# A change to a kernel

A Trainium2 kernel in raw Bass. Each change is traced through the code before it is run; then its result is given, and at the end why.

## The inputs

From the reference program:

~~~python
D_MODEL = 1024
BATCH = 1
SEQ = 256
DEPTH = 2
CHUNK = 64
N_MEM = 256
EPS = 1e-6
MEM_HEADS = 4
MEM_HEAD_DIM = 64
MEM_WIDTH = MEM_HEADS * MEM_HEAD_DIM
MAIN_WIDTH = D_MODEL - MEM_WIDTH
GLA_HEADS = 4
GLA_KEY_WIDTH = MAIN_WIDTH // 2
GLA_DK = GLA_KEY_WIDTH // GLA_HEADS
GLA_DV = MAIN_WIDTH // GLA_HEADS
GLA_GATE_RANK = 16
GLA_GATE_TAU = 16.0
FOX_HEADS = 12
FOX_HEAD_DIM = MAIN_WIDTH // FOX_HEADS
FOX_QBLOCK = 128
D_FF = 2816
N_EXPERTS = 8
TOP_K = 2
N_A_LAYERS = DEPTH // 2
N_B_LAYERS = DEPTH - N_A_LAYERS
N_DENSE = (DEPTH + 1) // 2
N_MOE = DEPTH // 2
A_IN_WIDTH = 2 * GLA_KEY_WIDTH + 2 * MAIN_WIDTH + GLA_GATE_RANK + MEM_WIDTH
B_IN_WIDTH = MAIN_WIDTH + MEM_WIDTH
KV_WIDTH = 2 * MAIN_WIDTH + FOX_HEADS
kernel_name = 'hybrid_gla_fox_yoco_moe_encoder'
_drawn_inputs = setup_inputs
def setup_inputs(seed: int = 0) -> dict:
    key = jax.random.key(seed)
    ks = jax.random.split(key, 24)
    f32 = jnp.float32
    def nrm(k, shape, fan_in):
        return jax.random.normal(k, shape, f32) * (fan_in ** -0.5)
    def gain(k, shape):
        return 1.0 + 0.02 * jax.random.normal(k, shape, f32)
    return {
        'x': jax.random.normal(ks[0], (BATCH, SEQ, D_MODEL), f32),
        'mem': jax.random.normal(ks[1], (BATCH, N_MEM, D_MODEL), f32),
        'norm_mix': gain(ks[2], (DEPTH, D_MODEL)),
        'norm_mem': gain(ks[3], (DEPTH, D_MODEL)),
        'norm_ffn': gain(ks[4], (DEPTH, D_MODEL)),
        'norm_kv': gain(ks[5], (D_MODEL,)),
        'norm_final': gain(ks[6], (D_MODEL,)),
        'w_in_a': nrm(ks[7], (N_A_LAYERS, D_MODEL, A_IN_WIDTH), D_MODEL),
        'w_gla_gate2': nrm(ks[8], (N_A_LAYERS, GLA_GATE_RANK, GLA_KEY_WIDTH), GLA_GATE_RANK),
        'b_gla_gate2': 0.01 * jax.random.normal(ks[9], (N_A_LAYERS, GLA_KEY_WIDTH), f32),
        'gla_onorm': gain(ks[10], (N_A_LAYERS, GLA_DV)),
        'w_in_b': nrm(ks[11], (N_B_LAYERS, D_MODEL, B_IN_WIDTH), D_MODEL),
        'w_kv': nrm(ks[12], (D_MODEL, KV_WIDTH), D_MODEL),
        'b_forget': 3.0 + 0.5 * jax.random.normal(ks[13], (FOX_HEADS,), f32),
        'w_mem_kv': nrm(ks[14], (DEPTH, D_MODEL, 2 * MEM_WIDTH), D_MODEL),
        'w_out': nrm(ks[15], (DEPTH, MAIN_WIDTH + MEM_WIDTH, D_MODEL), MAIN_WIDTH + MEM_WIDTH),
        'w_ff_gate': nrm(ks[16], (N_DENSE, D_MODEL, D_FF), D_MODEL),
        'w_ff_up': nrm(ks[17], (N_DENSE, D_MODEL, D_FF), D_MODEL),
        'w_ff_down': nrm(ks[18], (N_DENSE, D_FF, D_MODEL), D_FF),
        'w_router': nrm(ks[19], (N_MOE, D_MODEL, N_EXPERTS), D_MODEL),
        'w_moe_gate': nrm(ks[20], (N_MOE, N_EXPERTS, D_MODEL, D_FF), D_MODEL),
        'w_moe_up': nrm(ks[21], (N_MOE, N_EXPERTS, D_MODEL, D_FF), D_MODEL),
        'w_moe_down': nrm(ks[22], (N_MOE, N_EXPERTS, D_FF, D_MODEL), D_FF),
    }
def setup_inputs(seed=0):
    import zlib
    import numpy as np
    out = dict(_drawn_inputs(seed))
    spreads = {}
    factors = {'norm_mem': 3.531,
     'norm_kv': 3.634,
     'norm_final': 20.676,
     'b_gla_gate2': 13.149,
     'gla_onorm': 3.046,
     'norm_ffn': 2.976}
    for name, (base, spread) in spreads.items():
        noise = np.random.default_rng([zlib.crc32(name.encode()), seed]).standard_normal(out[name].shape)
        drawn = base * np.exp(spread * noise) if base else spread * noise
        out[name] = __import__('jax').numpy.asarray(drawn.astype(out[name].dtype))
    for name, factor in factors.items():
        out[name] = (out[name] * factor).astype(out[name].dtype)
    return out
~~~

## The kernel

This version passes the check below. Parts that the changes do not touch are left out, as marked.

~~~python
import concourse.bass as bass
from concourse import mybir
from contextlib import ExitStack
import numpy as np
F32 = mybir.dt.float32
F32R = mybir.dt.float32r
I32 = mybir.dt.int32
U32 = mybir.dt.uint32
ALU = mybir.AluOpType
ACT = mybir.ActivationFunctionType
AX = mybir.AxisListType.X
P = 128
D = 1024
KC = D // P
S = 256
# ... lines 16 to 26 left out
FC = 256
NF = DFF // FC
NE = 8
CAP = 128
UNIT = 4096
DOWN = 2048
NBODY = 2 * NF
TURNS = NE // 2
GU_SLOTS = (0, 1, 2) * 6 + (0, 1, 0, 2)
GU_PARTS, D_PARTS = 4, 2
NEG = -1e30
def constant_columns():
    at, cols = {}, 0
    for name, n in (("ident", P), ("tri16", P), ("tri", P), ("ones", P), ("levels", LEVELS * P),
                    ("causal", 3 * P), ("slots", 2 * P), ("earlier", NE * NE), ("mhalf", 8)):
        at[name] = (cols, n)
        cols += n
    return at, cols
def constant_table():
    at, cols = constant_columns()
    c = np.zeros((P, cols), np.float32)
# ... lines 48 to 65 left out
def early_jobs():
# ... lines 67 to 80 left out
    names = [f"TK{i}" for i in range(4)] + ["FG", "FK0", "FK1", "FK2", "CC"]
    names += ["FV00", "FV10", "FV01", "FV11", "FQ0", "FQ1", "FQ2", "MQ1"]
# ... lines 83 to 95 left out
        for fc in range(NF):
# ... lines 97 to 101 left out
def program(nc, a, table, out):
    at, ncols = constant_columns()
    ctx = ExitStack()
    with ctx:
# ... lines 106 to 109 left out
        def sem(name):
            if name not in sems:
                sems[name] = ctx.enter_context(nc.semaphore(name))
            return sems[name]
        X, CONST, SMALLS, ROW = 0, 2048, 4096, 4736
        XS, MIXED, HT, EXTRA = 5760, 7808, 9856, 11904
        RAW, SPLIT = 16104, 16104 + 4 * UNIT
# ... lines 117 to 125 left out
        raw = place("raw", RAW, 4 * UNIT).rearrange("p (s n) -> p s n", s=4)
        raw_down = raw[:, 3, :].rearrange("p (s n) -> p s n", s=2)
        arena = place("arena", SPLIT, 4 * UNIT + 2 * DOWN)
        gu_hi, gu_lo = ([place(f"gu_{n_}{i}", SPLIT + (2 * i + j) * UNIT, UNIT, F32R) for i in range(2)]
# ... lines 130 to 134 left out
        over = place("over", SMALLS + 616, 2, I32)
# ... lines 136 to 196 left out
        e_sg, e_h = place("expert_silu", at_, FC), place("expert_h", at_ + FC, FC)
# ... lines 198 to 205 left out
        square = {n: w(2) for n in ("x", "mem", "ffn0", "kv", "ffn1", "final")}
# ... lines 207 to 226 left out
        per, e_fill = [0] * 8, {}
# ... lines 228 to 231 left out
        for k in range(2):
# ... lines 233 to 237 left out
            fills = [n + TURNS * m_ for n, m_ in zip(fills, per)]
# ... lines 239 to 244 left out
        def filled(eng, name):
            b, n = fill[name]
            eng.wait_ge(sem(f"bank{b}_full"), n)
# ... lines 248 to 258 left out
        def e_count(T, u, name, less=0):
            (k, t_), turns = T, 0
            if u < 0:
                u, turns = u + 2, 1
            b, i = e_fill[u, name]
            i += start[k][b] - turns * per[b] - less
            assert i > 0
            return b, t_ * per[b] + i
        def count_filled(eng, count):
            eng.wait_ge(sem(f"bank{count[0]}_full"), count[1])
        def count_read(eng, count):
            eng.wait_ge(sem(f"bank{count[0]}_read"), count[1])
        def e_filled(eng, T, u, name):
            count_filled(eng, e_count(T, u, name))
        def e_read(eng, T, u, name):
            count_read(eng, e_count(T, u, name))
        def e_free(eng, T, u, name):
            count_read(eng, e_count(T, u, name, less=1))
        def e_bank(name):
            return psum[e_fill[0, name][0]]
        def e_full_sem(name):
            return sem(f"bank{e_fill[0, name][0]}_full")
        def e_read_sem(name):
            return sem(f"bank{e_fill[0, name][0]}_read")
        def chunk_done(eng, T, j):
            u, fc = divmod(j, NF)
            if fc == NF - 1:
                e_filled(eng, T, u, "D1")
            else:
                n = T[1] + TURNS * T[0]
                eng.wait_ge(sem("expert_chunks"), n * (2 * (NF - 1)) + ((NF - 1) * u + fc + 1))
        def chunk_no(n, j):
            return n * NBODY + (NF + j)
        def cols(wt, lo, hi):
            return wt.rearrange("(p c) n -> p c n", c=KC)[:, :, lo:hi]
        w_in_a, w_in_b = a["w_in_a"][0], a["w_in_b"][0]
        GLA_UNITS = [
            ("gates", 0, cols(w_in_a, 2304, 2576), "MQ"),
            ("q", 1, cols(w_in_a, 0, 384), "Q1"),
            ("k", 2, cols(w_in_a, 384, 768), "K1"),
            ("mem0", 3, cols(a["w_mem_kv"][0], 0, 512), "VM0"),
            ("v0", 1, cols(w_in_a, 768, 1152), "V10"),
            ("v1", 2, cols(w_in_a, 1152, 1536), "V11"),
            ("mem1", 0, cols(a["w_mem_kv"][1], 0, 512), "VM1"),
            ("r0", 3, cols(w_in_a, 1536, 1920), "R10"),
            ("r1", 1, cols(w_in_a, 1920, 2304), "R11"),
            ("out0a", 2, cols(a["w_out"][0], 0, 512), "WA1"),
# ... lines 306 to 322 stand in the diff
            arrived[name], unit_slot[name] = loaded[s_], s_
        for f_ in range(NF):
            loaded[DENSE_GU[f_]] += 32
            arrived[f"gu{f_}"] = loaded[DENSE_GU[f_]]
        for name, s_, _, _ in FOX_UNITS:
            loaded[s_] += 16
            arrived[name], unit_slot[name] = loaded[s_], s_
        DENSE_DOWN = [16 * (f_ // 2 + 1) for f_ in range(NF)]
        down_loaded = [16 * len(range(s_, NF, 2)) for s_ in range(2)]
        def weights(eng, name):
            s_ = unit_slot[name]
            eng.wait_ge(sem(f"raw{s_}_loaded"), arrived[name])
            src = next(u[2] for u in GLA_UNITS + FOX_UNITS if u[0] == name)
            return piece(raw[:, s_, :], 0, KC, src.shape[2])
        def piece(slot, lo, nc_, n):
            return slot[:, lo:lo + nc_ * n].rearrange("p (c n) -> p c n", c=nc_)
        def gu_arrived(eng, n, j):
            s_ = GU_SLOTS[j]
            eng.wait_ge(sem(f"raw{s_}_loaded"), n * (32 * GU_SLOTS.count(s_)) + (loaded[s_] + 32 * GU_SLOTS[:j + 1].count(s_)))
            return raw[:, s_, :]
        def dense_gu_arrived(eng, fc):
            eng.wait_ge(sem(f"raw{DENSE_GU[fc]}_loaded"), arrived[f"gu{fc}"])
        def down_arrived(eng, n, j):
            s_ = j % 2
            eng.wait_ge(sem(f"down{s_}_loaded"), n * (16 * NF) + (down_loaded[s_] + 16 * (j // 2 + 1)))
            return raw_down[:, s_, :]
        def fox_head_done(eng, h):
            if h % 4 == 3:
                filled(eng, f"FO{h // 4}")
            else:
                eng.wait_ge(sem("fox_heads"), 3 * (h // 4) + h % 4 + 1)
        SMALL = 16 * 16
        def overflow(eng, second_pass):
            eng.wait_ge(sem("overflow_known"), 1)
            most = eng.value_load(over[0:1, 0:1], min_val=0, max_val=S)
            with eng.If(most > CAP):
                second_pass()
        block = ctx.enter_context(nc.Block())
        @block.sync
        def _(sp):
            def unit(name, s_, src):
                n = src.shape[2]
                sp.dma_start(piece(raw[:, s_, :], 0, KC, n), src).then_inc(sem(f"raw{s_}_loaded"), 16)
            def gate_up(s_, wg, wu):
                for i, src in enumerate((wg, wu)):
# ... lines 368 to 373 stand in the diff
                    filled(sp, last[s_])
                unit(name, s_, src)
                last[s_] = job
            wg, wu, wd = a["w_ff_gate"][0], a["w_ff_up"][0], a["w_ff_down"][0]
            for f_ in range(NF):
                s_ = DENSE_GU[f_]
                if f_ < 3:
                    filled(sp, last[s_])
# ... lines 382 to 392 stand in the diff
                    filled(sp, last[s_])
                elif s_ == 3:
                    sp.wait_ge(sem("down_split"), D_PARTS * NF)
                else:
                    was = max(f_ for f_ in range(NF) if DENSE_GU[f_] == s_)
                    sp.wait_ge(sem("gu_split"), GU_PARTS * (was + 1))
                unit(name, s_, src)
                last[s_] = job
            def expert_gate_up(e, j):
                lo = (j % NF) * FC
                gate_up(GU_SLOTS[j], *(a[wt][0, bass.ds(e, 1), :, lo:lo + FC].rearrange("a (p c) n -> (a p) c n", c=KC)
                                       for wt in ("w_moe_gate", "w_moe_up")))
            def expert_down(e, j):
# ... lines 406 to 433 stand in the diff
            experts(0)
            overflow(sp, lambda: experts(1))
            for b in range(TB):
                sp.wait_ge(sem("out_ready"), b + 1)
                sp.dma_start(out[0, b * P:(b + 1) * P, :], xs[:, b, :]).then_inc(sem("stored"), 16)
            sp.wait_ge(sem("stored"), 32)
        @block.scalar
        def _(act):
            act.dma_start(x[:, :, :], a["x"].rearrange("a (b p) d -> p (a b) d", p=P)).then_inc(sem("x_loaded"), 16)
            act.dma_start(mixed[:, :, :], a["mem"].rearrange("a (b p) d -> p (a b) d", p=P)).then_inc(sem("mem_loaded"), 16)
            def evacuate(name, outs_ins):
                filled(act, name)
                for o, i, sc in outs_ins:
                    last = nc.scalar.activation(o, i, ACT.Copy, scale=sc)
                last.then_inc(read_sem(name), 1)
            def split_high(src, dst, parts, done, which=None):
                n = src.shape[1] // parts
                for i in range(parts) if which is None else which:
                    nc.scalar.activation(dst[:, n * i:n * i + n], src[:, n * i:n * i + n], ACT.Copy).then_inc(sem(done), 1)
            for name, src in (("x", x), ("mem", mixed)):
                act.wait_ge(sem(f"{name}_loaded"), 16)
                for b in range(TB):
                    if name == "mem":
                        act.wait_ge(sem("squares_x"), b + 1)
                    nc.scalar.activation(prod[b], src[:, b, :], ACT.Square,
                                         accum_out=square[name][:, b:b + 1]).then_inc(sem(f"squares_{name}"), 1)
            act.wait_ge(sem("small_loaded"), SMALL)
            def two_chunks(name, dst, gain, i):
                return [(dst[:, 2 * i + j, :], bank(name)[:, 256 * j:256 * j + 256], gains[gain][:, 2 * i + j:2 * i + j + 1])
                        for j in range(2)]
            for i in (0, 2):
                evacuate(f"TX{i}", two_chunks(f"TX{i}", hT, "mix0", i))
            act.wait_ge(sem("gate_abs"), 1)
            nc.scalar.activation(ez, ez, ACT.Exp).then_inc(sem("gate_exp"), 1)
            act.wait_ge(sem("gate_exp"), 1)
            nc.scalar.activation(ez, ez, ACT.Ln, bias=1.0).then_inc(sem("gate_log"), 1)
            for i in range(2):
                evacuate(f"Q{i}", [(qT[0:DK, 512 * i:512 * i + 512], bank(f"Q{i}")[0:DK, :], DK ** -0.5)])
            for i in range(2):
                evacuate(f"K{i}", [(kT[0:DK, 512 * i:512 * i + 512], bank(f"K{i}")[0:DK, :], 1.0)])
            for i in (0, 2):
                evacuate(f"TM{i}", two_chunks(f"TM{i}", mT0, "mem0", i) + two_chunks(f"TM{i}", mT1, "mem1", i))
            def two_heads(name, dst, scale):
                src = bank(name)[:, :].rearrange("p (a s) -> p a s", a=2)
                return [(dst[0:64, j::2, :], src[64 * j:64 * j + 64], scale) for j in range(2)]
            evacuate("MQ", two_heads("MQ", mqT0, MD ** -0.5))
# ... lines 480 to 483 left out
            def softmax_mem(layer, name, i, first):
                b, j = divmod(i, 2)
                act.wait_ge(sem("mem_max"), first + i + 1)
                pmx, p_ = m_max[layer], (pm0, pm1)[layer]
                for h in range(2):
                    last = nc.scalar.activation(p_[:, b, 2 * j + h, :], bank(name)[:, 256 * h:256 * h + 256], ACT.Exp,
                                                bias=pmx[:, b, 2 * j + h:2 * j + h + 1],
                                                accum_out=m_sum[layer][:, 4 * b + 2 * j + h:4 * b + 2 * j + h + 1])
                last.then_inc(read_sem(name), 1)
            level_exp(0)
            evacuate("V00", [(val[:, 0, 0:384], bank("V00")[:, 0:384], 1.0)])
            level_exp(1)
            evacuate("V10", [(val[:, 1, 0:384], bank("V10")[:, 0:384], 1.0)])
            level_exp(2)
            level_exp(3)
            evacuate("VM1", [(vm1[:, :, :].rearrange("p b n -> p (b n)"), bank("VM1")[:, :], 1.0)])
            level_exp(4)
            softmax_mem(0, "SM0", 0, 0)
            softmax_mem(0, "SM1", 1, 0)
            level_exp(5)
            softmax_mem(0, "SM2", 2, 0)
            softmax_mem(0, "SM3", 3, 0)
            act.wait_ge(sem("decay_diff"), LEVELS + 1)
            nc.scalar.activation(decay[0:DK, :], bT[0:DK, :], ACT.Exp).then_inc(sem("decay_exp"), 1)
            act.wait_ge(sem("key_diff"), 1)
            nc.scalar.activation(bT[0:DK, :], bT[0:DK, :], ACT.Exp).then_inc(sem("key_exp"), 1)
            evacuate("KH0", [(khat[:, 0, :, :].rearrange("p h k -> p (h k)"), bank("KH0")[:, 0:384], 1.0)])
            evacuate("KH1", [(khat[:, 1, :, :].rearrange("p h k -> p (h k)"), bank("KH1")[:, 0:384], 1.0)])
            for i in range(2):
                for b in range(TB):
                    filled(act, f"R{b}{i}")
                    if b + i == 0:
                        read(act, "TM3")
                    nc.scalar.activation(mixed[:, b, 384 * i:384 * i + 384], bank(f"R{b}{i}")[:, 0:384],
                                         ACT.Silu).then_inc(read_sem(f"R{b}{i}"), 1)
            for i in (0, 2):
                evacuate(f"PM{i}", [(pmT0[:, i % 2, i // 2, :, :].rearrange("p h t -> p (h t)"), bank(f"PM{i}")[:, :], 1.0)])
            act.wait_ge(sem("key_prod"), 1)
            for b in range(TB):
                for i in range(2):
                    filled(act, f"O{b}{i}")
                    for h in range(2):
                        n = 4 * b + 2 * i + h
                        nc.scalar.activation(decay[:, 192 * (n % 4):192 * (n % 4) + 192], bank(f"O{b}{i}")[:, 192 * h:192 * h + 192],
                                             ACT.Square, accum_out=o_sq[:, n:n + 1]).then_inc(sem("o_squares"), 1)
                    if b == 0 and i == 1:
                        act.wait_ge(sem("o_squares"), 4)
            for i in (0, 2):
# ... lines 532 to 540 stand in the diff
                read(act, last)
                for b in range(TB):
                    nc.scalar.activation(xs[:, b, :], x[:, b, :], ACT.Square,
                                         accum_out=square[name][:, b:b + 1]).then_inc(sem(f"squares_{name}"), 1)
            x_squares("ffn0", "WB1")
            for i in range(4):
                filled(act, f"TF{i}")
                for o, src, gain in two_chunks(f"TF{i}", d_xT[0], "ffn0", i):
                    last = nc.scalar.activation(o, src, ACT.Copy, scale=gain)
                last.then_inc(sem("dense_x_high"), 1)
            def dense_gu_high(fc, which):
                if fc >= NF:
                    return
                if 0 in which:
                    dense_gu_arrived(act, fc)
                    if fc >= 2:
                        filled(act, f"G{fc - 2}_1")
                split_high(raw[:, DENSE_GU[fc], :], gu_hi[fc % 2], GU_PARTS, "gu_high", which)
            def dense_down_high(fc):
                if fc >= NF:
                    return
                act.wait_ge(sem(f"down{fc % 2}_loaded"), DENSE_DOWN[fc])
# ... lines 563 to 568 stand in the diff
                    if fc > 0:
                        read(act, f"G{fc - 1}_{b}")
                    nc.scalar.activation(d_sg[:, b, :], bank(f"G{fc}_{b}")[:, 0:FC], ACT.Silu).then_inc(sem("dense_silu"), 1)
                dense_gu_high(fc + 2, (0, 1))
                filled(act, f"T{fc}")
                if fc > 0:
                    act.wait_ge(sem("dense_chunks"), fc)
                nc.scalar.activation(d_hT[0][:, :, :].rearrange("p j t -> p (j t)"), bank(f"T{fc}")[:, :],
                                     ACT.Copy).then_inc(sem("dense_hT_high"), 1)
                dense_gu_high(fc + 2, (2, 3))
                dense_down_high(fc + 1)
            x_squares("kv", "Y3")
            for i in (0, 2):
                evacuate(f"TK{i}", two_chunks(f"TK{i}", hT, "kv", i) + two_chunks(f"TK{i}", hT2, "mix1", i))
            act.wait_ge(sem("forget_abs"), 1)
            nc.scalar.activation(fe, fe, ACT.Exp).then_inc(sem("forget_exp"), 1)
            act.wait_ge(sem("forget_exp"), 1)
            nc.scalar.activation(fe, fe, ACT.Ln, bias=1.0).then_inc(sem("forget_log"), 1)
            for i in range(3):
                evacuate(f"FK{i}", [(fkT[0:64, 4 * i + j:4 * i + j + 3:2, :],
                                     bank(f"FK{i}")[64 * j:64 * j + 64, :].rearrange("p (a s) -> p a s", a=2), 1.0) for j in range(2)])
            filled(act, "CC")
            nc.scalar.activation(negcT[0:FH, :], bank("CC")[0:FH, 0:256], ACT.Copy, scale=-1.0)
            nc.scalar.activation(cT[0:FH, :], bank("CC")[0:FH, 0:256], ACT.Copy).then_inc(read_sem("CC"), 1)
            read(act, "CC")
            act.wait_ge(sem("aug_set"), 2)
            act.dma_start(fkT[64:65, :, :], negcT[0:FH, :]).then_inc(sem("aug_loaded"), 16)
            act.dma_start(fqT[65:66, :, :], cT[0:FH, :]).then_inc(sem("aug_loaded"), 16)
            for b in range(TB):
                evacuate(f"FV{b}0", [(val[:, b, 0:384], bank(f"FV{b}0")[:, 0:384], 1.0)])
            for i in range(3):
                evacuate(f"FQ{i}", [(fqT[0:64, 4 * i + j:4 * i + j + 3:2, :],
                                     bank(f"FQ{i}")[64 * j:64 * j + 64, :].rearrange("p (a s) -> p a s", a=2), FD ** -0.5) for j in range(2)])
            evacuate("MQ1", two_heads("MQ1", mqT1, MD ** -0.5))
            for i in range(4):
                softmax_mem(1, f"N{i}", i, 4)
            act.wait_ge(sem("fox_max"), 1)
            for h in range(FH):
                for b in range(TB):
                    lo, hi = (0, 128) if b == 0 else (128, 384)
                    if h % 4 == 0 and b == 0 and h > 0:
                        act.wait_ge(sem("fox_max"), h // 4 + 1)
                    nc.scalar.activation(logits[:, h, lo:hi], logits[:, h, lo:hi], ACT.Exp, bias=f_max[:, 2 * h + b:2 * h + b + 1],
                                         accum_out=f_sum[:, 2 * h + b:2 * h + b + 1]).then_inc(sem("fox_exp"), 1)
            for i in (0, 2):
                evacuate(f"PN{i}", [(pmT1[:, i % 2, i // 2, :, :].rearrange("p h t -> p (h t)"), bank(f"PN{i}")[:, :], 1.0)])
            for h in range(0, FH, 2):
# ... lines 616 to 621 left out
            for j in range(2):
                split_high(gu_arrived(act, 0, j), gu_hi[j], GU_PARTS, "gu_high")
            split_high(down_arrived(act, 0, 0), down_hi, D_PARTS, "down_high")
# ... lines 625 to 632 left out
            def gu_high(n, T, j, which):
# ... lines 634 to 636 left out
                split_high(raw[:, GU_SLOTS[j], :], gu_hi[j % 2], GU_PARTS, "gu_high", which)
            def down_high(n, T, j):
                src = down_arrived(act, n, j)
                chunk_done(act, T, j - 1)
                split_high(src, down_hi, D_PARTS, "down_high")
# ... lines 642 to 646 left out
            def experts(k):
                def turn(t_, final):
                    T, n = (k, t_), t_ + TURNS * k
                    for j in range(NBODY):
                        u, fc = divmod(j, NF)
                        ahead2 = None if final and j + 2 >= NBODY else ((n, T, j + 2) if j + 2 < NBODY else (n + 1, (k, t_ + 1), j + 2 - NBODY))
                        ahead1 = None if final and j + 1 >= NBODY else ((n, T, j + 1) if j + 1 < NBODY else (n + 1, (k, t_ + 1), 0))
                        e_filled(act, T, u, f"G{fc}")
                        e_read(act, T, (j - 1) // NF, f"G{(j - 1) % NF}")
                        nc.scalar.activation(e_sg[0:CAP, :], e_bank(f"G{fc}")[0:CAP, 0:FC],
                                             ACT.Silu).then_inc(sem("expert_silu"), 1)
                        if ahead2:
                            gu_high(*ahead2, (0, 1))
# ... lines 660 to 667 left out
                        if ahead2:
                            gu_high(*ahead2, (2, 3))
# ... lines 670 to 678 left out
                if k > 0:
                    for j in range(2):
                        gu_high(TURNS * k, (k, 0), j, range(GU_PARTS))
                    down_high(TURNS * k, (k, 0), 0)
                tokens(around[k]["GH0"], around[k]["GH1"])
                with act.Fori(0, TURNS - 1) as t_:
                    turn(t_, False)
                turn(TURNS - 1, True)
# ... lines 687 to 689 left out
            for b in range(TB):
                nc.scalar.activation(xs[:, b, :], x[:, b, :], ACT.Square,
                                     accum_out=square["final"][:, b:b + 1]).then_inc(sem("squares_final"), 1)
        @block.gpsimd
        def _(pool):
# ... lines 695 to 703 left out
            loads += [(w2[0:RANK, :], a["w_gla_gate2"][0]), (w2[RANK:RANK + 1, :], a["b_gla_gate2"]),
                      (wf, cols(a["w_kv"], 1536, 1548)), (wr, cols(a["w_router"][0], 0, NE)),
# ... lines 706 to 712 left out
            for name in ("x", "mem", "gla", "ffn0", "kv", "ffn1", "final"):
# ... lines 714 to 721 left out
        def _(dve):
# ... lines 723 to 727 left out
            def evacuate(name, outs_ins):
                filled(dve, name)
# ... lines 730 to 774 left out
            def level_prod(n):
# ... lines 776 to 780 left out
                if n >= 2:
                    filled(dve, f"L{n - 2}_1")
# ... lines 783 to 786 left out
            def level_mask(n):
                for b in range(TB):
                    filled(dve, f"L{n}_{b}")
# ... lines 790 to 798 left out
            def mem_max(layer, name, i):
                b, j = divmod(i, 2)
                filled(dve, name)
# ... lines 802 to 837 left out
            filled(dve, "L4_1")
            nc.vector.tensor_tensor(prod[0][0:DK, :], decay[0:DK, :], qT[0:DK, :], ALU.mult).then_inc(sem("query_prod"), 1)
            dve.wait_ge(sem("key_exp"), 1)
            filled(dve, "L5_1")
            nc.vector.tensor_tensor(prod[1][0:DK, :], bT[0:DK, :], kT[0:DK, :], ALU.mult).then_inc(sem("key_prod"), 1)
            for c in range(3):
                for i in range(2):
                    name = f"U{c}_{i}"
                    filled(dve, name)
                    if c == 0:
                        ins = nc.vector.tensor_copy(state[0:DK, 0, 2 * i:2 * i + 2, :].rearrange("k h v -> k (h v)"),
                                                    bank(name)[0:DK, 0:384])
                        if i == 0:
                            dve.wait_ge(sem("key_prod"), 1)
                    else:
                        for j in range(2):
                            h = 2 * i + j
                            ins = nc.vector.scalar_tensor_tensor(
                                state[0:DK, c, h, :], state[0:DK, c - 1, h, :], alast[0:DK, 4 * h + c:4 * h + c + 1],
                                bank(name)[0:DK, 192 * j:192 * j + 192], ALU.mult, ALU.add)
                    ins.then_inc(read_sem(name), 1)
                read(dve, f"U{c}_1")
            def memory_values(layer, name, scores):
                read(dve, scores)
                link(nc.vector.reciprocal(m_inv[layer], m_sum[layer]))
                filled(dve, name)
                inv = m_inv[layer].rearrange("p (b h) -> p b h", b=TB)
                for b in range(TB):
                    last = nc.vector.tensor_tensor(
                        mixed[:, b, MAIN:D].rearrange("p (h n) -> p h n", h=MH),
                        bank(name)[:, 256 * b:256 * b + 256].rearrange("p (h n) -> p h n", h=MH),
                        inv[:, b, :].unsqueeze(2).to_broadcast([P, MH, MD]), ALU.mult)
                last.then_inc(read_sem(name), 1)
            for i in (1, 3):
                evacuate(f"PM{i}", [(pmT0[:, i % 2, i // 2, :, :].rearrange("p h t -> p (h t)"), bank(f"PM{i}")[:, :], None)])
            memory_values(0, "MV", "SM3")
            dve.wait_ge(sem("o_squares"), 8)
            nc.vector.tensor_scalar(o_mean, o_sq, 1.0 / DV, EPS, ALU.mult, ALU.add).then_inc(sem("mean_gla"), 1)
            dve.wait_ge(sem("rstd_gla"), 1)
            read(dve, "R11")
            for b in range(TB):
                for i in range(2):
                    for h in (2 * i, 2 * i + 1):
                        part = mixed[:, b, DV * h:DV * (h + 1)]
                        last = nc.vector.scalar_tensor_tensor(part, bank(f"O{b}{i}")[:, DV * (h % 2):DV * (h % 2) + DV],
                                                              o_rstd[:, 4 * b + h:4 * b + h + 1], part, ALU.mult, ALU.mult)
                    last.then_inc(read_sem(f"O{b}{i}"), 1)
            for i in (1, 3):
                evacuate(f"TO{i}", two_chunks(f"TO{i}", hT, "onorm", i))
            def split_low(src, hi_, lo_, parts, what, count, which=None):
                n = src.shape[1] // parts
                for i in range(parts) if which is None else which:
                    at_ = slice(n * i, n * i + n)
                    dve.wait_ge(sem(f"{what}_high"), count + (i + 1))
# ... lines 892 to 899 stand in the diff
                part = x[:, b, 512 * half:512 * half + 512]
                nc.vector.tensor_tensor(part, part, bank(name)[:, :], ALU.add).then_inc(read_sem(name), 1)
            for n_, half in (("WA", 0), ("WB", 1)):
                for b in range(TB):
                    add_to_stream(f"{n_}{b}", b, half)
            read(dve, "WB1")
            normed("ffn0", x, xs, "ffn0_ready")
            for i in range(4):
                filled(dve, f"TF{i}")
                dve.wait_ge(sem("dense_x_high"), i + 1)
                for (lo_, src, gain), (hi_, _, _) in zip(two_chunks(f"TF{i}", d_xT[1], "ffn0", i), two_chunks(f"TF{i}", d_xT[0], "ffn0", i)):
                    last = nc.vector.scalar_tensor_tensor(lo_, src, gain, hi_.bitcast(F32), ALU.mult, ALU.subtract)
                last.then_inc(read_sem(f"TF{i}"), 1)
# ... lines 913 to 918 stand in the diff
                for b in range(TB):
                    dve.wait_ge(sem("dense_silu"), TB * fc + b + 1)
                    nc.vector.tensor_tensor(d_h[:, b, :], d_sg[:, b, :], bank(f"G{fc}_{b}")[:, FC:2 * FC],
                                            ALU.mult).then_inc(read_sem(f"G{fc}_{b}"), 1)
                dense_gu_low(fc + 2, (0, 1))
                dve.wait_ge(sem("dense_hT_high"), fc + 1)
                nc.vector.tensor_tensor(d_hT[1][:, :, :].rearrange("p j t -> p (j t)"), bank(f"T{fc}")[:, :],
                                        d_hT[0][:, :, :].rearrange("p j t -> p (j t)").bitcast(F32),
                                        ALU.subtract).then_inc(read_sem(f"T{fc}"), 1)
                dense_gu_low(fc + 2, (2, 3))
                if fc + 1 < NF:
                    split_low(raw_down[:, (fc + 1) % 2, :], down_hi, down_lo, D_PARTS, "down", D_PARTS * (fc + 1))
            for b in range(TB):
                for half in range(2):
                    add_to_stream(f"Y{2 * b + half}", b, half)
            read(dve, "Y3")
            normed("kv", x, xs, "kv_ready")
            for t_ in (fqT, fkT):
                nc.vector.memset(t_[64:66, :, :], 1.0).then_inc(sem("aug_set"), 1)
            for i in (1, 3):
                evacuate(f"TK{i}", two_chunks(f"TK{i}", hT, "kv", i) + two_chunks(f"TK{i}", hT2, "mix1", i))
            filled(dve, "FG")
            fzb = fz.rearrange("p (b h) -> p b h", b=TB)
            nc.vector.tensor_tensor(fzb, bank("FG")[:, 0:24].rearrange("p (b h) -> p b h", b=TB),
                                    bf.unsqueeze(1).to_broadcast([P, TB, FH]), ALU.add).then_inc(read_sem("FG"), 1)
            read(dve, "FG")
            nc.vector.scalar_tensor_tensor(fe, fz, -1.0, fz, ALU.mult, ALU.min).then_inc(sem("forget_abs"), 1)
            flat = fl.rearrange("p b h -> p (b h)")
            link(nc.vector.tensor_scalar(flat, fz, 0.0, None, ALU.min))
            dve.wait_ge(sem("forget_log"), 1)
            nc.vector.tensor_tensor(flat, flat, fe, ALU.subtract).then_inc(sem("log_forget"), 1)
            for b in range(TB):
                evacuate(f"FV{b}1", [(val[:, b, 384:768], bank(f"FV{b}1")[:, 0:384], None)])
            for i in range(4):
                mem_max(1, f"N{i}", i)
            fm = f_max.rearrange("p (h b) -> p h b", b=TB)
            for h in range(FH):
                filled(dve, f"S{h}")
                nc.vector.tensor_tensor(logits[:, h, :], bank(f"S{h}")[:, 0:384], const("causal"),
                                        ALU.add).then_inc(read_sem(f"S{h}"), 1)
                if h % 4 == 3:
                    read(dve, f"S{h}")
                    g_ = slice(h - 3, h + 1)
                    nc.vector.reduce_max(fm[:, g_, 0], logits[:, g_, 0:128], AX)
                    link(nc.vector.reduce_max(fm[:, g_, 1], logits[:, g_, 128:384], AX))
                    part = f_max[:, 2 * (h - 3):2 * (h + 1)]
                    nc.vector.tensor_scalar(part, part, -1.0, None, ALU.mult).then_inc(sem("fox_max"), 1)
# ... lines 966 to 969 left out
            def fox_values(g_):
                filled(dve, f"FO{g_}")
# ... lines 972 to 990 left out
            for j in range(2):
                split_low(raw[:, GU_SLOTS[j], :], gu_hi[j], gu_lo[j], GU_PARTS, "gu", GU_PARTS * (NF + j))
            split_low(raw_down[:, 0, :], down_hi, down_lo, D_PARTS, "down", D_PARTS * NF)
# ... lines 994 to 1009 left out
            filled(dve, "RL")
# ... lines 1011 to 1032 left out
            filled(dve, "POS")
# ... lines 1034 to 1037 left out
            filled(dve, "CNT")
# ... lines 1039 to 1058 left out
            def experts(k):
                def turn(t_, final):
                    T, n = (k, t_), t_ + TURNS * k
                    for j in range(NBODY):
                        u, fc = divmod(j, NF)
                        ahead2 = None if final and j + 2 >= NBODY else ((n, j + 2) if j + 2 < NBODY else (n + 1, j + 2 - NBODY))
                        ahead1 = None if final and j + 1 >= NBODY else ((n, j + 1) if j + 1 < NBODY else (n + 1, 0))
                        def gu_low(which):
                            if ahead2:
                                m_, i = ahead2
                                split_low(raw[:, GU_SLOTS[i], :], gu_hi[i % 2], gu_lo[i % 2], GU_PARTS, "gu",
                                          chunk_no(m_, i) * GU_PARTS, which)
                        dve.wait_ge(sem("expert_silu"), n * NBODY + (j + 1))
                        e_filled(dve, T, (j - 1) // NF, f"T{(j - 1) % NF}")
                        nc.vector.tensor_tensor(e_h[0:CAP, :], e_sg[0:CAP, :], e_bank(f"G{fc}")[0:CAP, FC:2 * FC],
# ... lines 1074 to 1078 left out
                        dve.wait_ge(sem("hT_high"), n * NBODY + (j + 1))
# ... lines 1080 to 1094 left out
                        if ahead1:
                            m_, i = ahead1
                            split_low(raw_down[:, i % 2, :], down_hi, down_lo, D_PARTS, "down", chunk_no(m_, i) * D_PARTS)
                if k == 0:
                    filled(dve, "TR3")
# ... lines 1100 to 1107 left out
                if k > 0:
                    for j in range(2):
                        split_low(raw[:, GU_SLOTS[j], :], gu_hi[j], gu_lo[j], GU_PARTS, "gu", chunk_no(TURNS * k, j) * GU_PARTS)
                    split_low(raw_down[:, 0, :], down_hi, down_lo, D_PARTS, "down", chunk_no(TURNS * k, 0) * D_PARTS)
                tokens(around[k]["GL0"], around[k]["GL1"])
                with dve.Fori(0, TURNS - 1) as t_:
                    turn(t_, False)
                turn(TURNS - 1, True)
                e_read(dve, (k, TURNS - 1), 1, "SC3")
# ... lines 1117 to 1122 left out
            nc.vector.tensor_scalar(mean["final"], square["final"], 1.0 / D, EPS, ALU.mult, ALU.add).then_inc(sem("mean_final"), 1)
            dve.wait_ge(sem("rstd_final"), 1)
            for b in range(TB):
                nc.vector.scalar_tensor_tensor(xs[:, b, :], x[:, b, :], rstd["final"][:, b:b + 1], gain_row,
                                               ALU.mult, ALU.mult).then_inc(sem("out_ready"), 1)
        @block.tensor
        def _(pe):
# ... lines 1130 to 1299 left out
            def three(o, lhs, rhs, first, last_):
                mm(o, lhs[0], rhs[0], start=first, stop=False)
                mm(o, lhs[0], rhs[1], start=False, stop=False)
                return mm(o, lhs[1], rhs[0], start=False, stop=last_)
            gate_up = [[t_.rearrange("p (a c n) -> p c a n", a=2, c=KC) for t_ in pair] for pair in zip(gu_hi, gu_lo)]
            down_w = [t_.rearrange("p (j n) -> p j n", j=2) for t_ in (down_hi, down_lo)]
            def dense_up(fc, b):
                pe.wait_ge(sem("gu_split"), GU_PARTS * (fc + 1))
# ... lines 1308 to 1315 left out
            for fc in range(NF):
# ... lines 1317 to 1327 left out
                pe.wait_ge(sem("down_split"), D_PARTS * (fc + 1))
# ... lines 1329 to 1355 left out
            head_pairs("FK", ("fk0", "fk1"), hT)
# ... lines 1357 to 1365 left out
            head_pairs("FQ", ("fq0", "fq1"), hT2)
            columns_by("MQ1", hT2, weights(pe, "fmq"), [0, P], P)
            read(pe, "MQ1"), read(pe, "KM1"), read(pe, "VM1")
# ... lines 1369 to 1371 left out
            read(pe, "FQ2"), read(pe, "FK2")
# ... lines 1373 to 1445 left out
            def experts(k):
                def turn(t_):
                    T, n = (k, t_), t_ + TURNS * k
                    def up(u, fc, chunks):
                        j = NF * u + fc
                        if 0 in chunks:
                            pe.wait_ge(sem("gu_split"), (chunk_no(n, j) + 1) * GU_PARTS)
# ... lines 1453 to 1458 left out
                    for u in range(2):
# ... lines 1460 to 1471 left out
                        for fc in range(NF):
# ... lines 1473 to 1485 left out
                            pe.wait_ge(sem("down_split"), (chunk_no(n, NF * u + fc) + 1) * D_PARTS)
# ... lines 1487 to 1500 left out
                with pe.Fori(0, TURNS) as t_:
                    turn(t_)
                e_read(pe, (k, TURNS - 1), 1, "D0"), e_read(pe, (k, TURNS - 1), 1, "D1")
# ... lines 1504 to 1506 left out
_INS = ["x", "mem", "norm_mix", "norm_mem", "norm_ffn", "norm_kv", "norm_final", "w_in_a", "w_gla_gate2", "b_gla_gate2",
        "gla_onorm", "w_in_b", "w_kv", "b_forget", "w_mem_kv", "w_out", "w_ff_gate", "w_ff_up", "w_ff_down", "w_router",
# ... lines 1509 to 1523 left out
~~~

## The check

Each version is built for the chip and then run in the instruction-level simulator with its race detector on. The run must end, and the outputs must be finite and agree with the reference within bounds. A version can fail by a data race, a semaphore race, a deadlock, NaN or inf, wrong values, a read of memory that it has not written, or a refusal by the build. The simulator fills memory that was never written with NaN and refuses most reads of bytes that still belong to an earlier tile.

## Change 1, to the kernel above

~~~diff
--- before.py
+++ after.py
@@ -306,17 +306,17 @@
             ("out0b", 0, cols(a["w_out"][0], 512, 1024), "WB1"),
         ]
         FOX_UNITS = [
-            ("fk0", 2, cols(a["w_kv"], 0, 384), "FK1"),
-            ("fk1", 0, cols(a["w_kv"], 384, 768), "FK2"),
-            ("fv0", 1, cols(a["w_kv"], 768, 1152), "FV10"),
+            ("fk0", 0, cols(a["w_kv"], 0, 384), "FK1"),
+            ("fk1", 1, cols(a["w_kv"], 384, 768), "FK2"),
+            ("fv0", 2, cols(a["w_kv"], 768, 1152), "FV10"),
             ("fv1", 3, cols(a["w_kv"], 1152, 1536), "FV11"),
-            ("fq0", 2, cols(w_in_b, 0, 384), "FQ1"),
-            ("fq1", 0, cols(w_in_b, 384, 768), "FQ2"),
-            ("fmq", 1, cols(w_in_b, 768, 1024), "MQ1"),
+            ("fq0", 0, cols(w_in_b, 0, 384), "FQ1"),
+            ("fq1", 1, cols(w_in_b, 384, 768), "FQ2"),
+            ("fmq", 2, cols(w_in_b, 768, 1024), "MQ1"),
             ("out1a", 3, cols(a["w_out"][1], 0, 512), "XA1"),
             ("out1b", 2, cols(a["w_out"][1], 512, 1024), "XB1"),
         ]
-        DENSE_GU = [(2 + f_) % 3 for f_ in range(NF)]
+        DENSE_GU = [(1 + f_) % 3 for f_ in range(NF)]
         arrived, unit_slot, loaded = {}, {}, [0] * 4
         for name, s_, _, _ in GLA_UNITS:
             loaded[s_] += 16
@@ -368,6 +368,9 @@
                     sp.dma_start(piece(raw[:, s_, :], 2048 * i, KC, FC), src).then_inc(sem(f"raw{s_}_loaded"), 16)
             def down(s_, wd):
                 sp.dma_start(raw_down[:, s_, :].rearrange("p (j n) -> p j n", j=2), wd).then_inc(sem(f"down{s_}_loaded"), 16)
+            LAG = 2
+            def dense_downs(f_):
+                return {0: [0], 1: [], 2: [1]}.get(f_, [f_ - LAG] + [f_ - 1, f_] * (f_ == NF - 1))
             last = {}
             for name, s_, src, job in GLA_UNITS:
                 if s_ in last:
@@ -382,11 +385,12 @@
                 else:
                     sp.wait_ge(sem("gu_split"), GU_PARTS * (f_ - 2))
                 gate_up(s_, cols(wg, f_ * FC, (f_ + 1) * FC), cols(wu, f_ * FC, (f_ + 1) * FC))
-                if f_ == 0:
-                    filled(sp, last[3])
-                elif f_ >= 2:
-                    sp.wait_ge(sem("down_split"), D_PARTS * (f_ - 1))
-                down(f_ % 2, wd[f_ * FC:(f_ + 1) * FC, :].rearrange("(p j) n -> p j n", j=2))
+                for i in dense_downs(f_):
+                    if i == 0:
+                        filled(sp, last[3])
+                    elif i >= 2:
+                        sp.wait_ge(sem("down_split"), D_PARTS * (i - 1))
+                    down(i % 2, wd[i * FC:(i + 1) * FC, :].rearrange("(p j) n -> p j n", j=2))
             last = {}
             for name, s_, src, job in FOX_UNITS:
                 if s_ in last:
@@ -406,28 +410,42 @@
                 lo = (j % NF) * FC
                 down(j % 2, a["w_moe_down"][0, bass.ds(e, 1), lo:lo + FC, :].rearrange("a (p j) n -> (a p) j n", j=2))
             AHEAD = 3
-            def chunk(n, t_, j, first):
-                s_, e = GU_SLOTS[j], t_ * 2 + j // NF
+            def load_gate_up(n, t_, j, first):
+                s_ = GU_SLOTS[j]
                 if not first:
                     was = max(i for i in range(j - NBODY, j) if GU_SLOTS[i] == s_)
                     sp.wait_ge(sem("gu_split"), (chunk_no(n, was) + 1) * GU_PARTS)
-                elif j < 3:
+                else:
                     filled(sp, last[s_])
-                expert_gate_up(e, j)
+                expert_gate_up(t_ * 2 + j // NF, j)
+            def load_down(n, t_, j, first=False):
                 if not first or j >= 2:
                     sp.wait_ge(sem("down_split"), (chunk_no(n, j - 2) + 1) * D_PARTS)
                 elif j == 0:
                     filled(sp, last[3])
-                expert_down(e, j)
+                expert_down(t_ * 2 + j // NF, j)
             def experts(k):
-                for j in range(AHEAD):
-                    chunk(TURNS * k, 0, j, k == 0)
+                n = TURNS * k
+                load_gate_up(n, 0, 0, k == 0)
+                load_down(n, 0, 0, k == 0)
+                load_gate_up(n, 0, 1, k == 0)
+                load_gate_up(n, 0, 2, k == 0)
                 def turn(t_, final):
+                    n = t_ + TURNS * k
                     for j in range(AHEAD, NBODY):
-                        chunk(t_ + TURNS * k, t_, j, False)
-                    if not final:
+                        load_down(n, t_, j - LAG)
+                        load_gate_up(n, t_, j, False)
+                    if final:
+                        for j in range(NBODY - LAG, NBODY):
+                            load_down(n, t_, j)
+                    else:
+                        following = t_ + (TURNS * k + 1), t_ + 1
                         for j in range(AHEAD):
-                            chunk(t_ + (TURNS * k + 1), t_ + 1, j, False)
+                            if j < LAG:
+                                load_down(n, t_, NBODY - LAG + j)
+                            else:
+                                load_down(*following, j - LAG)
+                            load_gate_up(*following, j, False)
                 with sp.Fori(0, TURNS - 1) as t_:
                     turn(t_, False)
                 turn(TURNS - 1, True)
@@ -532,9 +550,8 @@
                 evacuate(f"TO{i}", two_chunks(f"TO{i}", hT, "onorm", i))
             act.wait_ge(sem("o_squares"), 8)
             read(act, "O11"), read(act, "MV")
-            for fc in range(2):
-                dense_gu_arrived(act, fc)
-                split_high(raw[:, DENSE_GU[fc], :], gu_hi[fc], GU_PARTS, "gu_high")
+            dense_gu_arrived(act, 0)
+            split_high(raw[:, DENSE_GU[0], :], gu_hi[0], GU_PARTS, "gu_high")
             act.wait_ge(sem("down0_loaded"), DENSE_DOWN[0])
             split_high(raw_down[:, 0, :], down_hi, D_PARTS, "down_high")
             def x_squares(name, last):
@@ -563,6 +580,7 @@
                 if fc > 0:
                     act.wait_ge(sem("dense_chunks"), fc)
                 split_high(raw_down[:, fc % 2, :], down_hi, D_PARTS, "down_high")
+            dense_gu_high(1, range(GU_PARTS))
             for fc in range(NF):
                 for b in range(TB):
                     filled(act, f"G{fc}_{b}")
@@ -892,8 +910,7 @@
                     nc.vector.tensor_tensor(lo_[:, at_], src[:, at_], hi_[:, at_].bitcast(F32),
                                             ALU.subtract).then_inc(sem(f"{what}_split"), 1)
             read(dve, "O11"), read(dve, "MV")
-            for fc in range(2):
-                split_low(raw[:, DENSE_GU[fc], :], gu_hi[fc], gu_lo[fc], GU_PARTS, "gu", GU_PARTS * fc)
+            split_low(raw[:, DENSE_GU[0], :], gu_hi[0], gu_lo[0], GU_PARTS, "gu", 0)
             split_low(raw_down[:, 0, :], down_hi, down_lo, D_PARTS, "down", 0)
             def add_to_stream(name, b, half):
                 filled(dve, name)
@@ -913,6 +930,7 @@
             def dense_gu_low(fc, which):
                 if fc < NF:
                     split_low(raw[:, DENSE_GU[fc], :], gu_hi[fc % 2], gu_lo[fc % 2], GU_PARTS, "gu", GU_PARTS * fc, which)
+            dense_gu_low(1, range(GU_PARTS))
             for fc in range(NF):
                 if fc > 0:
                     filled(dve, f"T{fc - 1}")
~~~

### Trace

1. The diff in order.
   - `FOX_UNITS`: slots are permuted 2→0, 0→1, 1→2, and `out1b` stays in slot 2. `DENSE_GU` becomes `(1 + f_) % 3`.
   - SP helpers: `LAG = 2` and `dense_downs(f_)` are new. They choose which down pieces go out in iteration `f_`.
   - SP dense loop: the down loads follow `dense_downs`. They touch `raw_down` halves 0 and 1 and `down0_loaded`, `down1_loaded`.
   - SP experts: `chunk` is divided into `load_gate_up` and `load_down`, with down two chunks behind.
   - ACT: only chunk 0 is split before the residual adds. Chunk 1 is split by `dense_gu_high(1, range(GU_PARTS))`.
   - DVE: the same, with `dense_gu_low(1, range(GU_PARTS))`.

2. Fox slots. After the dense loop `DENSE_GU` is f8→0, f9→1, f10→2.
   - `fk0` (slot 0) waits `gu_split` 4·9, `fk1` (slot 1) waits 4·10, and `fv0` (slot 2) waits 4·11. Each is the `was` of its own slot.
   - `fv1` waits `down_split` 22. `fq0` waits FK1, `fq1` waits FK2, `fmq` waits FV10, `out1a` waits FV11 and `out1b` waits MQ1.
   - `arrived` and `unit_slot` are computed from the same lists, so the consumers follow the permutation. `last` ends as slot 0 FQ1, 1 FQ2, 2 XB1, 3 XA1.

3. Dense gate/up slots. The GLA list leaves `last` as 0 WB1, 1 R11, 2 WA1, 3 R10.
   - f0 takes slot 1 after R11, f1 takes slot 2 after WA1, and f2 takes slot 0 after WB1.
   - f3 takes slot 1 after `gu_split` ≥ 4, so after chunk 0's split. f10 takes slot 2 after `gu_split` ≥ 32, so after chunk 7, its former occupant. The gate/up reuse is covered.

4. The early split loses an implied wait, since chunk 0 formerly sat behind WA1. Can `gu_hi[0]` now overwrite something that WA still reads?
   - WA reads `hT` (9856) and raw slot 2. `gu_hi[0]` begins at `SPLIT`, which is 16104 + 16384, so neither is hit. `read(act, "O11"), read(act, "MV")` remain in front.
   - Some arena tenants are placed on lines left out. No printed line shows a reader there after O11 and MV.

5. Do the split counts survive the move of chunk 1?
   - ACT raises `gu_high` to 4 for chunk 0, and `dense_gu_high(1, ...)` takes it to 8. For `fc = 1` it waits `dense_gu_arrived(act, 1)` and skips the `fc >= 2` branch.
   - DVE's call passes count `GU_PARTS * 1`, so it waits 5 to 8. Its increments bring `gu_split` to 8 after chunk 0's 4.
   - Both calls precede the `fc` loops and follow their definitions. Chunk 2 comes later in iteration 0. The order is unchanged.

6. Down loads by hand, from `{0: [0], 1: [], 2: [1]}.get(f_, [f_ - LAG] + ...)` with NF = 11.
   - f0: [0]. f1: []. f2: [1]. f3 is not a key, so the default gives [3 − 2] = [1]. f4: [2]. f5: [3]. f9: [7]. f10: [8, 9, 10].
   - The full list is 0, 1, 1, 2, 3, …, 10. That is twelve loads for eleven chunks, and piece 1 is loaded twice.

7. Does anything order the two loads of piece 1?
   - At f2 the code passes `if i == 0` and `elif i >= 2` without a wait and runs `down(1, ...)`, which writes `raw_down[:, 1, :]` and adds 16 to `down1_loaded`.
   - At f3 the only wait is `sp.wait_ge(sem("gu_split"), GU_PARTS * (f_ - 2))`, value 4. It proves that chunk 0's gate/up was split, which says nothing about the f2 down DMA.
   - Chunk 0's split stands ahead of `add_to_stream` on DVE and needs only the slot 1 arrival, so 4 may be reached before SP passes WB1. SP then issues two gate/up DMAs and the second `down(1, ...)` behind the first.
   - The Trainium skill's DMA page, under "Two DMAs through the same engine are not ordered", states that being on one queue does not order writes and that only the completion semaphore does. SP never waits on `down1_loaded`. Two DMA writes to the same bytes are unordered.

8. Readers of that half. ACT's `dense_down_high(1)` at the end of `fc = 0` waits `down1_loaded` ≥ `DENSE_DOWN[1]` = 16·(0+1) = 16, then reads `raw_down[:, 1, :]`. DVE reads it again in `split_low`.
   - The second DMA may still be writing then. Both DMAs carry the same source bytes, so the values for chunk 1 may come out right while the accesses remain unordered.
   - The value 16 can also be met by a mixture of both DMAs' increments. The same page warns of two DMAs in flight sharing a semaphore.

9. Later counts. Chunk 3 waits `DENSE_DOWN[3]` = 32. With two loads of piece 1 the semaphore is at 32 before piece 3 is issued at f5.
   - ACT could split old bytes for chunk 3 or overlap its DMA. Every later wait on `down1_loaded` is 16 too low, the expert ones from `down_loaded[1]` included, since that is 16·5 = 80 where 96 arrive.
   - The half 0 loads are 0, 2, 4, 6, 8, 10, once each, and match.

10. Could SP block instead? At f10 the down waits are 14, 16 and 18, all of which the earlier chunks' splits reach. Gate/up 10 needs only `gu_split` 32, made in iteration 5. No cycle appears, and extra increments cannot block a `wait_ge`.

11. Experts, turn 0.
    - `load_gate_up` 0 waits FQ1, `load_down` 0 waits XA1, then gate/up 1 waits FQ2 and gate/up 2 waits XB1.
    - j = 3 loads down 1 with `down_split` ≥ (chunk_no(0, −1)+1)·2 = 22. Half 1 is free because XA1 was already awaited.
    - j = 21 loads down 19. A turn that is not final adds 20, 21 and the following turn's 0, and the next turn starts at 1. The final turn adds 20 and 21. Each piece appears once, so the steady code is sound by itself and inherits only the shifted base of step 9.

12. Weighing. The duplicate load of piece 1 is certain from `dense_downs`. The second write at f3 meets the unawaited write at f2, ahead of ACT's wait for 16 at the end of chunk 0. The ambiguous `down1_loaded` wait (a semaphore race) and the stale chunk 3 data (wrong values) follow from the same line but are met later. The forecast is a data race on `raw_down[:, 1, :]`, with a semaphore race as the nearest alternative.

Verdict before the run: it fails with a data race (chance of passing: 3 in 100).

### Result

The version failed with a data race.

~~~text
RaceCondition: Single-core race (core 0)
WRITE(raw_57) without proper synchronization with prior op WRITE(raw_57) that updates down1_loaded to 16, but this WRITE only waited on down1_loaded >= 0. Both are SDMA packets (numbered per (queue, engine) ring, over the whole run, in the order their producers registered them): prior is packets on HWDGE queue of SP (qSPDynamicHW) engines 0,1,2,3,4,5,6,7,8,9,10,11,12,13,14,15 (#18 on engine 0); current is packets on HWDGE queue of SP (qSPDynamicHW) engines 0,1,2,3,4,5,6,7,8,9,10,11,12,13,14,15 (#21 on engine 0): same ring (engine 0), but no packet from #18 up to (not including) #21 carries DMB [cut]
Prior Instruction I-119 :  SP DMACopy out=[dt.float32@raw_57_set+14336:[[16384, 128], [1, 2048]]] in=[dt.float32@in_w_ff_down_set+262144:[[2048, 128], [1, 2048]]] queue=qSPDynamicHW mode=Copy oob_is_err=True cce_op=AluOpType.bypass single_packet=False ant_dge_precooked=True  update:S[down1_loaded]+=16
Current Instruction I-123 :  SP DMACopy out=[dt.float32@raw_57_set+14336:[[16384, 128], [1, 2048]]] in=[dt.float32@in_w_ff_down_set+262144:[[2048, 128], [1, 2048]]] queue=qSPDynamicHW mode=Copy oob_is_err=True cce_op=AluOpType.bypass single_packet=False ant_dge_precooked=True  update:S[down1_loaded]+=16
~~~

## Trying a fix

Steps 6 and 7 found this. I-119 is the f2 load, I-123 the f3 load: raw_57 offset 14336 is half 1, input offset 262144 is piece 1. Between #18 and #21 lie f3's two gate/up DMAs. The message is cut after "DMB".

~~~diff
--- before.py
+++ after.py
@@ -371,5 +371,5 @@
             LAG = 2
             def dense_downs(f_):
-                return {0: [0], 1: [], 2: [1]}.get(f_, [f_ - LAG] + [f_ - 1, f_] * (f_ == NF - 1))
+                return {0: [0], 1: [], 2: []}.get(f_, [f_ - LAG] + [f_ - 1, f_] * (f_ == NF - 1))
             last = {}
             for name, s_, src, job in GLA_UNITS:
~~~

Each piece now loads once: 0 at f0, 1 at f3, 2 at f4, then 8, 9, 10 at f10, so DENSE_DOWN and down_loaded match again. Piece 1 waits only for gu_split 4, which needs no second down piece; later waits name splits of pieces already loaded. The remaining risk is the earlier chunk 0 split over arena tenants on left-out lines, which the first fault may have hidden. Chance of passing: 83 in 100.

The patched version passed the check.

The run confirms that with each piece loaded once the check passes; the patched version was not run on a chip. The patch cures the fault and keeps `LAG`, giving up only the f2 place: piece 1 now follows f3's gate/up DMAs. Emptying f3 instead would also mend it; not run. "Piece 1 waits only for gu_split 4" is false: in program order SP has also passed `filled(sp, last[3])` and WB1.

## Why change 1 failed

The deciding rule is that one queue does not order the writes of two DMAs; a wait on the first one's completion does. It comes from the message and from the Trainium skill's DMA page. Before the change, iteration `f_` loaded piece `f_` and no other, and from `f_ >= 2` a wait on `down_split` freed the half first.

The reported pair carries equal bytes and alone would do little on a chip. The surplus 16 does more: chunk 3's wait can pass before piece 3 has landed, so ACT may split old or partial bytes. The code permits that harm; not run.

The trace in hindsight. The forecast before the first run was right. Steps 6 and 7 decided it. Step 7's remark that chunk 0's split "needs only the slot 1 arrival" is too narrow, since the split also stands behind the `o_squares` wait on ACT and the reads of O11 and MV; its conclusion, that no wait covers the f2 load, holds.

Step 9 overstates one point: `down1_loaded` can be at 32 before piece 3 is issued, but no SP wait makes sure that the second load of piece 1 has landed by then.

Step 4 rests partly on left-out arena placements; the patched version keeps that early split and passed in the simulator. It also keeps the slot permutation and the expert loops of steps 2 and 11. The second faults in steps 8 and 9, the ambiguous count and the early wait of chunk 3, were not reported. The patched version has neither, because piece 1 is loaded once.

To carry over. When a schedule of loads is rewritten as a lookup with a default, list what each iteration yields around the special keys and at the last trip, and check that every piece is issued exactly once. A repeat into the same bytes with no completion wait between the two loads is an unordered write. Any repeat that the wait counts leave out, ordered or not, also makes every later wait on that cumulative semaphore too low.
